# Software-pipelined final combine stage: loads and stores both on the sync queue, vector steps of neighbouring token tiles interleaved

A Trainium2 kernel in raw Bass, reviewed for correctness before it was run.

## The reference

~~~python
import jax, jax.numpy as jnp
from jax import lax
import numpy as np
D_MODEL = 1024
BATCH = 1
SEQ = 4096
DEPTH = 1
CHUNK = 64
N_META = 16
WINDOW = 128
WIN_CHUNKS = WINDOW // CHUNK
HEAD_DIM = 64
N_Q_HEADS = 8
N_KV_HEADS = 2
Q_PER_KV = N_Q_HEADS // N_KV_HEADS
ATTN_WIDTH = N_Q_HEADS * HEAD_DIM
KV_WIDTH = N_KV_HEADS * HEAD_DIM
CONV_WIDTH = D_MODEL // 2
CONV_K = 3
N_BRANCH = 2
N_GROUPS = 4
EXPERTS_PER_GROUP = 8
N_EXPERTS = N_GROUPS * EXPERTS_PER_GROUP
TOP_K = 2
EXPERT_HIDDEN = D_MODEL // 2
LN_EPS = 1e-5
NEG_INF = -1e30
IN_WIDTHS = (ATTN_WIDTH, KV_WIDTH, KV_WIDTH, CONV_WIDTH, CONV_WIDTH, CONV_WIDTH, N_BRANCH * D_MODEL)
IN_COLS = sum(IN_WIDTHS)
IN_SPLITS = tuple(int(c) for c in np.cumsum(IN_WIDTHS)[:-1])
kernel_name = "hybrid_swa_sink_shortconv_hiermoe_deepnorm"
def _layernorm(x, g, b):
    xf = x.astype(jnp.float32)
    mu = jnp.mean(xf, axis=-1, keepdims=True)
    var = jnp.mean(jnp.square(xf - mu), axis=-1, keepdims=True)
    y = (xf - mu) * lax.rsqrt(var + LN_EPS) * g.astype(jnp.float32) + b.astype(jnp.float32)
    return y.astype(x.dtype)
def _alibi_slopes():
    s = 2.0 ** (-8.0 * (np.arange(N_Q_HEADS) + 1) / N_Q_HEADS)
    return jnp.asarray(s, dtype=jnp.float32).reshape(N_KV_HEADS, Q_PER_KV)
def _alibi_bias(qpos, kpos, valid):
    dist = jnp.abs(qpos[:, :, None] - kpos[:, None, :]).astype(jnp.float32)
    bias = -_alibi_slopes()[:, :, None, None, None] * dist
    return jnp.where(valid[:, None, :], bias, NEG_INF)
def _sink_attend(q, k, v, bias, sinks):
    s = jnp.einsum('bnqkgd,bnskd->bkgnqs', q.astype(jnp.float32), k.astype(jnp.float32))
    s = s * (HEAD_DIM ** -0.5) + bias
    sink = sinks.astype(jnp.float32).reshape(N_KV_HEADS, Q_PER_KV)[None, :, :, None, None, None]
    sink = jnp.broadcast_to(sink, s.shape[:-1] + (1,))
    p = jax.nn.softmax(jnp.concatenate([s, sink], axis=-1), axis=-1)[..., :-1]
    o = jnp.einsum('bkgnqs,bnskd->bnqkgd', p, v.astype(jnp.float32))
    return o.astype(q.dtype)
def _window_attention(q, k, v, sinks):
    B, L, _ = q.shape
    S = L - N_META
    nc = S // CHUNK
    q = q.reshape(B, L, N_KV_HEADS, Q_PER_KV, HEAD_DIM)
    k = k.reshape(B, L, N_KV_HEADS, HEAD_DIM)
    v = v.reshape(B, L, N_KV_HEADS, HEAD_DIM)
    qm, km, vm = q[:, :N_META], k[:, :N_META], v[:, :N_META]
    mpos = jnp.arange(N_META)
    bias_m = _alibi_bias(mpos[None], mpos[None], jnp.ones((1, N_META), dtype=bool))
    o_meta = _sink_attend(qm[:, None], km[:, None], vm[:, None], bias_m, sinks)[:, 0]
    qr = q[:, N_META:].reshape(B, nc, CHUNK, N_KV_HEADS, Q_PER_KV, HEAD_DIM)
    kr = k[:, N_META:].reshape(B, nc, CHUNK, N_KV_HEADS, HEAD_DIM)
    vr = v[:, N_META:].reshape(B, nc, CHUNK, N_KV_HEADS, HEAD_DIM)
    shifts = list(range(WIN_CHUNKS - 1, 0, -1))
    def _band(t, tm):
        pad = ((0, 0), (0, 0), (0, 0), (0, 0), (0, 0))
        parts = [jnp.broadcast_to(tm[:, None], (B, nc, N_META, N_KV_HEADS, HEAD_DIM))]
        for j in shifts:
            parts.append(jnp.pad(t, ((0, 0), (j, 0)) + pad[2:])[:, :nc])
        parts.append(t)
        return jnp.concatenate(parts, axis=2)
    kb, vb = _band(kr, km), _band(vr, vm)
    cidx = jnp.arange(nc)[:, None]
    cpos = N_META + cidx * CHUNK + jnp.arange(CHUNK)[None]
    kpos = jnp.concatenate([jnp.broadcast_to(mpos[None], (nc, N_META))]
                           + [cpos - j * CHUNK for j in shifts] + [cpos], axis=1)
    valid = jnp.concatenate([jnp.ones((nc, N_META), dtype=bool)]
                            + [jnp.broadcast_to(cidx >= j, (nc, CHUNK)) for j in shifts]
                            + [jnp.ones((nc, CHUNK), dtype=bool)], axis=1)
    o_real = _sink_attend(qr, kb, vb, _alibi_bias(cpos, kpos, valid), sinks)
    return jnp.concatenate([o_meta.reshape(B, N_META, ATTN_WIDTH),
                            o_real.reshape(B, S, ATTN_WIDTH)], axis=1)
def _causal_depthwise_conv(u, w):
    return lax.conv_general_dilated(u, w[:, None, :].astype(u.dtype), window_strides=(1,),
                                    padding=[(CONV_K - 1, 0)],
                                    dimension_numbers=('NWC', 'WIO', 'NWC'),
                                    feature_group_count=u.shape[-1])
def _mixer(h, w_in, sinks, conv_w, w_attn_out, w_conv_out, w_o):
    proj = h @ w_in
    q, k, v, cb, cc, ch, gates = jnp.split(proj, IN_SPLITS, axis=-1)
    y_attn = _window_attention(q, k, v, sinks) @ w_attn_out
    y_conv = (cb * _causal_depthwise_conv(cc * ch, conv_w)) @ w_conv_out
    g = jax.nn.sigmoid(gates.astype(jnp.float32)).astype(h.dtype)
    g_attn, g_conv = jnp.split(g, N_BRANCH, axis=-1)
    return (g_attn * y_attn + g_conv * y_conv) @ w_o
def _hier_moe(h, w_rg, b_rg, w_re, b_re, w_gate, w_up, w_down):
    B, L, D = h.shape
    xt = h.reshape(-1, D)
    T = xt.shape[0]
    g_prob = jax.nn.softmax((xt @ w_rg + b_rg).astype(jnp.float32), axis=-1)
    g_top, g_idx = lax.top_k(g_prob, 1)
    e_logits = (xt @ w_re + b_re).astype(jnp.float32).reshape(T, N_GROUPS, EXPERTS_PER_GROUP)
    sel = jnp.broadcast_to(g_idx[:, :, None], (T, 1, EXPERTS_PER_GROUP))
    e_in = jnp.take_along_axis(e_logits, sel, axis=1)[:, 0]
    e_top, e_loc = lax.top_k(e_in, TOP_K)
    weight = g_top * jax.nn.softmax(e_top, axis=-1)
    eid = (g_idx * EXPERTS_PER_GROUP + e_loc).reshape(-1)
    tok = jnp.repeat(jnp.arange(T), TOP_K)
    order = jnp.argsort(eid)
    sizes = jnp.bincount(eid, length=N_EXPERTS).astype(jnp.int32)
    tok_s = tok[order]
    xs = xt[tok_s]
    a = jax.nn.silu(lax.ragged_dot(xs, w_gate, sizes)) * lax.ragged_dot(xs, w_up, sizes)
    ys = lax.ragged_dot(a, w_down, sizes) * weight.reshape(-1)[order][:, None].astype(h.dtype)
    out = jnp.zeros_like(xt).at[tok_s].add(ys)
    return out.reshape(B, L, D)
def setup_inputs(seed: int = 0) -> dict:
    key = jax.random.key(seed)
    ks = jax.random.split(key, 24)
    f32 = jnp.float32
    beta = (8.0 * DEPTH) ** -0.25
    nrm = lambda k, shape, s: jax.random.normal(k, shape, f32) * s
    D = D_MODEL
    col_scale = np.ones((IN_COLS,), np.float32)
    v0 = ATTN_WIDTH + KV_WIDTH
    col_scale[v0:v0 + KV_WIDTH] = beta
    w_in = nrm(ks[2], (DEPTH, D, IN_COLS), D ** -0.5) * jnp.asarray(col_scale)
    return {
        "x": nrm(ks[0], (BATCH, SEQ, D), 1.0),
        "meta_tokens": nrm(ks[1], (N_META, D), 1.0),
        "ln0_g": 1.0 + nrm(ks[3], (D,), 0.02),
        "ln0_b": nrm(ks[4], (D,), 0.02),
        "w_in": w_in,
        "attn_sinks": nrm(ks[5], (DEPTH, N_Q_HEADS), 1.0),
        "conv_w": nrm(ks[6], (DEPTH, CONV_K, CONV_WIDTH), CONV_K ** -0.5),
        "w_attn_out": nrm(ks[7], (DEPTH, ATTN_WIDTH, D), beta * ATTN_WIDTH ** -0.5),
        "w_conv_out": nrm(ks[8], (DEPTH, CONV_WIDTH, D), beta * CONV_WIDTH ** -0.5),
        "w_o": nrm(ks[9], (DEPTH, D, D), beta * D ** -0.5),
        "ln1_g": 1.0 + nrm(ks[10], (DEPTH, D), 0.02),
        "ln1_b": nrm(ks[11], (DEPTH, D), 0.02),
        "w_router_group": nrm(ks[12], (DEPTH, D, N_GROUPS), D ** -0.5),
        "b_router_group": nrm(ks[13], (DEPTH, N_GROUPS), 0.01),
        "w_router_expert": nrm(ks[14], (DEPTH, D, N_EXPERTS), D ** -0.5),
        "b_router_expert": nrm(ks[15], (DEPTH, N_EXPERTS), 0.01),
        "w_exp_gate": nrm(ks[16], (DEPTH, N_EXPERTS, D, EXPERT_HIDDEN), D ** -0.5),
        "w_exp_up": nrm(ks[17], (DEPTH, N_EXPERTS, D, EXPERT_HIDDEN), D ** -0.5),
        "w_exp_down": nrm(ks[18], (DEPTH, N_EXPERTS, EXPERT_HIDDEN, D), beta * EXPERT_HIDDEN ** -0.5),
        "ln2_g": 1.0 + nrm(ks[19], (DEPTH, D), 0.02),
        "ln2_b": nrm(ks[20], (DEPTH, D), 0.02),
    }
def reference(x, meta_tokens, ln0_g, ln0_b, w_in, attn_sinks, conv_w, w_attn_out, w_conv_out,
              w_o, ln1_g, ln1_b, w_router_group, b_router_group, w_router_expert,
              b_router_expert, w_exp_gate, w_exp_up, w_exp_down, ln2_g, ln2_b):
    alpha = (2.0 * DEPTH) ** 0.25
    B = x.shape[0]
    meta = jnp.broadcast_to(meta_tokens[None].astype(x.dtype), (B, N_META, D_MODEL))
    h = _layernorm(jnp.concatenate([meta, x], axis=1), ln0_g, ln0_b)
    for l in range(DEPTH):
        mix = _mixer(h, w_in[l], attn_sinks[l], conv_w[l], w_attn_out[l], w_conv_out[l], w_o[l])
        h = _layernorm(alpha * h + mix, ln1_g[l], ln1_b[l])
        ffn = _hier_moe(h, w_router_group[l], b_router_group[l], w_router_expert[l],
                        b_router_expert[l], w_exp_gate[l], w_exp_up[l], w_exp_down[l])
        h = _layernorm(alpha * h + ffn, ln2_g[l], ln2_b[l])
    return h[:, N_META:]
_drawn_inputs = setup_inputs
def setup_inputs(seed=0):
    import zlib
    import numpy as np
    out = dict(_drawn_inputs(seed))
    spreads = {}
    factors = {'meta_tokens': 64.0,
     'attn_sinks': 33.031,
     'b_router_group': 27.268,
     'b_router_expert': 22.361,
     'ln2_g': 8.065,
     'ln2_b': 8.377,
     'w_attn_out': 4.239}
    for name, (base, spread) in spreads.items():
        noise = np.random.default_rng([zlib.crc32(name.encode()), seed]).standard_normal(out[name].shape)
        drawn = base * np.exp(spread * noise) if base else spread * noise
        out[name] = __import__('jax').numpy.asarray(drawn.astype(out[name].dtype))
    for name, factor in factors.items():
        out[name] = (out[name] * factor).astype(out[name].dtype)
    return out
~~~

## The kernel before

This version passed the check below.

Parts that the change does not touch are left out, as marked.

~~~python
import concourse.bass as bass
from concourse import mybir
from contextlib import ExitStack
import math
FP32 = mybir.dt.float32
F32R = mybir.dt.float32r
I32 = mybir.dt.int32
ALU = mybir.AluOpType
ACT = mybir.ActivationFunctionType
AX = mybir.AxisListType.X
P = 128
ALPHA = 2.0 ** 0.25
LN_EPS = 1e-5
NEG_INF = -1e30
CHUNK = 64
HEAD = 64
HEADS = 8
PAIRS = HEADS // 2
TAPS = 3
TOK = 512
TILES = TOK // P
def hold(eng, sem, value):
    eng.wait_ge(sem, value)
    eng.nop(nofuse=True)
def layernorm_stats(v, rows, x, stats, moments, ln_step, step0, ln_moments):
    half = x.shape[1] // 2
    v.bn_stats(stats[0:rows, 0, :], x[:, 0:half])
    v.bn_stats(stats[0:rows, 1, :], x[:, half:2 * half]).then_inc(ln_step, 1)
    hold(v, ln_step, step0 + 1)
    v.bn_aggr(moments[0:rows, :], stats[0:rows, :, :]).then_inc(ln_moments, 1)
def rsqrt(po, rows, moments, rstd, minus_half, ln_rstd, count):
    po.tensor_scalar(rstd[0:rows, :], moments[0:rows, 1:2], LN_EPS, None, ALU.add).then_inc(ln_rstd, 1)
    po.wait_ge(ln_rstd, count + 1)
    po.tensor_tensor(rstd[0:rows, :], rstd[0:rows, :], minus_half[0:rows, :], ALU.pow).then_inc(ln_rstd, 1)
def mixer(nc, t, x, w_in, w_attn_out, w_conv_out, w_o, h1):
    D = x.shape[1]
    S = x.shape[0]
    KD = D // P
    BLOCKS = S // TOK
    AW = w_attn_out.shape[0]
    CW = w_conv_out.shape[0]
    KA, KC = AW // P, CW // P
    KVW = 128
    META = t["meta"].shape[0]
    PREV = META + CHUNK
    KEYS = PREV + P
# ... lines 47 to 62 left out
    N = len(strips)
    RAW = 5
# ... lines 65 to 68 left out
    UNITS = 2 * TILES
# ... lines 70 to 76 left out
    NOUT = len(outputs)
# ... lines 78 to 96 left out
    with ExitStack() as ctx:
        def sb(name, shape, dt=FP32):
            return ctx.enter_context(nc.sbuf_tensor(name, shape, dt))
        def sem(name):
            return ctx.enter_context(nc.semaphore(name))
# ... lines 102 to 155 left out
        banks = [ctx.enter_context(nc.psum_tensor(f"bank{i}", [P, TOK], FP32)) for i in range(8)]
# ... lines 157 to 159 left out
        with ExitStack() as c1, nc.Block() as block:
            def sem1(name):
                return c1.enter_context(nc.semaphore(name))
# ... lines 163 to 192 left out
            def _(po):
# ... lines 194 to 220 left out
                for n, (rows, xx) in enumerate(lns):
                    po.wait_ge(ln_moments, n + 1)
                    rsqrt(po, rows, moments, rstd, minus_half, ln_rstd, 2 * n)
                    po.wait_ge(ln_normed, n + 1)
                    po.tensor_tensor(xx, xx, g0[0:rows, :], ALU.mult).then_inc(ln_scaled, 1)
                    po.wait_ge(ln_scaled, n + 1)
                    po.tensor_tensor(xx, xx, b0[0:rows, :], ALU.add).then_inc(ln_done, 1)
            @block.vector
            def _(v):
# ... lines 230 to 234 left out
                for n, (rows, xx) in enumerate(lns):
                    v.wait_ge(meta_in if n == 0 else x_in, 16)
                    layernorm_stats(v, rows, xx, stats, moments, ln_step, n, ln_moments)
                    v.wait_ge(ln_moments, n + 1)
                    v.wait_ge(ln_rstd, 2 * n + 2)
                    v.tensor_scalar(xx, xx, moments[0:rows, 0:1], rstd[0:rows, 0:1], ALU.subtract, ALU.mult)\
                     .then_inc(ln_normed, 1)
# ... lines 242 to 245 left out
                    else:
                        for half in range(2):
# ... lines 248 to 250 left out
                            v.tensor_tensor(hT_lo[dst], tp[q % 2][:, :].rearrange("p (k c) -> p k c", k=4),
                                            hT_hi[dst].bitcast(FP32), ALU.subtract).then_inc(tp_taken_dve, 1)
                v.memset(h[:, :, :], 0.0)
                for n, (kind, i) in enumerate(meta_strips):
# ... lines 255 to 277 left out
            def _(pe):
                pe.wait_ge(ident_ready, 1)
                pe.wait_ge(ln_done, 1)
                for k in range(KD):
                    mm = pe.transpose(tp[0][:, k * META:(k + 1) * META], hm[:, k * P:(k + 1) * P],
                                      ident[0:META, 0:META])
                mm.then_inc(tp_ready, 1)
                for n in range(1, len(lns)):
                    pe.wait_ge(ln_done, n + 1)
                    for half in range(2):
                        q = 2 * (n - 1) + half
# ... lines 289 to 332 left out
        HX_AT = {WO0 + i: i for i in range(2 * TILES)}
        LNS = 2 * TILES
# ... lines 335 to 339 left out
        with nc.Block() as block:
            @block.sync
            def _(sp):
                with sp.Fori(0, BLOCKS) as b:
                    for s, (kind, i) in enumerate(strips):
# ... lines 345 to 347 left out
                        if s - 3 in LN1_AT:
                            i1 = LN1_AT[s - 3]
                            hold(sp, ln_done, b * LNS + i1 + 1)
                            sp.dma_start(h1[bass.ds(b * TOK + i1 * P, P), :], h[:, i1, :]).then_inc(h1_out[i1], 16)
                        if s - 8 in LN1_AT:
                            i1 = LN1_AT[s - 8]
                            hold(sp, h_copied, b * TILES + i1 + 1)
                            nxt = (b + 1) % BLOCKS
                            sp.dma_start(xs[:, i1, :], x[bass.ds(nxt * TOK + i1 * P, P), :]).then_inc(x_in[i1], 16)
                for i1 in range(TILES):
                    sp.wait_ge(ln_done, BLOCKS * LNS + i1 + 1)
                    sp.dma_start(h1[BLOCKS * TOK + i1 * P:BLOCKS * TOK + (i1 + 1) * P, :], h[:, i1, :])\
                      .then_inc(h1_out[i1], 16)
# ... lines 361 to 363 left out
            def _(po):
                def scale(n, i1, rows, gain, shift):
                    hold(po, ln_moments, n + 1)
                    rsqrt(po, P, moments, rstd, minus_half, ln_rstd, 2 * n)
                    po.wait_ge(ln_normed, n + 1)
                    po.tensor_tensor(rows[:, i1, :], rows[:, i1, :], gain[:, :], ALU.mult).then_inc(ln_scaled, 1)
                    po.wait_ge(ln_scaled, n + 1)
                    po.tensor_tensor(rows[:, i1, :], rows[:, i1, :], shift[:, :], ALU.add).then_inc(ln_done, 1)
                with po.Fori(0, BLOCKS) as b:
                    for i1 in range(TILES):
# ... lines 374 to 455 left out
            DVE_STEPS = 3 * UNITS + 1 + TILES + 2 * TILES + 4 * KC
            @block.vector
            def _(v):
                def layernorm(n, i1, rows):
                    layernorm_stats(v, P, rows[:, i1, :], stats, moments, ln_step, n, ln_moments)
                    v.wait_ge(ln_moments, n + 1)
                    v.wait_ge(ln_rstd, 2 * n + 2)
                    v.tensor_scalar(rows[:, i1, :], rows[:, i1, :], moments[:, 0:1], rstd[:, 0:1],
                                    ALU.subtract, ALU.mult).then_inc(ln_normed, 1)
                v.sem_inc(lo_ready, RAW)
                v.sem_inc(strip_done, 2)
# ... lines 467 to 470 left out
                with v.Fori(0, BLOCKS) as b:
# ... lines 472 to 476 left out
                    def split_lo(s):
                        v.wait_ge(hi_ready, b * N + s + 1)
                        v.tensor_tensor(w_lo[:, s % 2, :], raw[:, s % RAW, :], w_hi[:, s % 2, :].bitcast(FP32),
                                        ALU.subtract).then_inc(lo_ready, 1)
                    def output(s, part=0):
                        n = out_no[(s, part)]
# ... lines 483 to 493 left out
                    for s, (kind, i) in enumerate(strips):
# ... lines 495 to 502 left out
                        if n >= 4 and n % 2 == 0 and (n - 4) // 2 < TILES:
                            tt = (n - 4) // 2
                            v.wait_ge(oThi_ready, b * TILES + tt + 1)
                            v.tensor_tensor(oT_lo[:, :, tt * P:(tt + 1) * P],
                                            quad[3][:, :].rearrange("p (k c) -> p k c", k=KA),
                                            oT_hi[:, :, tt * P:(tt + 1) * P].bitcast(FP32),
                                            ALU.subtract).then_inc(oTlo_ready, 1)
                        if 0 <= n < UNITS:
                            tt, half = n // 2, n % 2
# ... lines 512 to 558 left out
                        if kind == "cb":
# ... lines 560 to 564 left out
                            v.tensor_tensor(zT_lo[:, i, :], work[3][:, 0:TOK], zT_hi[:, i, :].bitcast(FP32),
                                            ALU.subtract).then_inc(zlo_ready, 1)
                        if kind == "out":
                            taken_by_act(s - 1)
# ... lines 569 to 576 left out
                            v.tensor_tensor(mT_lo[:, i, :], work[2][:, 0:TOK], mT_hi[:, i, :].bitcast(FP32),
                                            ALU.subtract).then_inc(mlo_ready, 1)
                        if 1 <= n <= UNITS:
                            v.wait_ge(pT_ready, b * UNITS + n)
                            v.tensor_copy(pTb[0:PREV, (n - 1) % 2, :], tp[1][0:PREV, :]).then_inc(pTb_taken, 1)
                        if s in HX_AT:
# ... lines 583 to 586 left out
                            v.tensor_tensor(hT_lo[dst], tp[q % 2][:, :].rearrange("p (k c) -> p k c", k=4),
                                            hT_hi[dst].bitcast(FP32), ALU.subtract).then_inc(hx_lo, 1)
                        if kind == "wo" and i % 4 == 3:
                            half = i // 4
                            if half == 0:
                                v.wait_ge(h_copied, b * TILES + TILES)
                            for tt in range(TILES):
# ... lines 594 to 598 left out
                                v.scalar_tensor_tensor(out=part, in0=part, scalar=ALPHA, in1=quad[tt][:, :],
                                                       op0=ALU.mult, op1=ALU.add).then_inc(wo_taken, 1)
                    assert steps[0] == DVE_STEPS
                v.wait_ge(wo_taken, BLOCKS * 2 * TILES + 1)
# ... lines 603 to 605 left out
            def _(pe):
                def product(out, hi, lo, x_hi, x_lo, first, last):
                    pe.matmul(out, hi, x_hi, start=first, stop=False)
                    pe.matmul(out, hi, x_lo, start=False, stop=False)
                    return pe.matmul(out, lo, x_hi, start=False, stop=last)
                with pe.Fori(0, BLOCKS) as b:
                    pe.wait_ge(hx_lo, b * 2 * TILES + 1)
                    for s, (kind, i) in enumerate(strips):
# ... lines 614 to 688 left out
                        else:
# ... lines 690 to 693 left out
                            for part, (x_hi, x_lo, k0, ks) in enumerate(parts):
                                no = out_no[(s, part)]
                                pe.wait_ge(pj_taken[no % 2], b * (NOUT // 2) + no // 2 + 1)
                                for k in range(ks):
                                    w = slice((k0 + k) * P, (k0 + k + 1) * P)
                                    mm = product(pj[no % 2][:, :], w_hi[:, s % 2, w], w_lo[:, s % 2, w],
                                                 x_hi[:, k, :], x_lo[:, k, :], k == 0, k == ks - 1)
                                mm.then_inc(strip_done if part == len(parts) - 1 else branch_ready, 1)
                        if 1 <= n <= UNITS:
                            buf = (n - 1) % 2
# ... lines 704 to 714 left out
                        if s in HX_AT:
                            q = HX_AT[s]
                            pe.wait_ge(ln_done, b * LNS + TILES + q // 2 + 1)
                            if q >= 2:
                                pe.wait_ge(hx_lo, b * 2 * TILES + q)
# ... lines 720 to 723 left out
def route(nc, t, h1, keep):
    S, D = h1.shape[0] - TOK, h1.shape[1]
    KD = D // P
    NT = S // P
    G, E = t["w_rg"].shape[1], t["w_re"].shape[1]
    EG = E // G
    L = G + E
    slot1, slot2, weight1, weight2, slot_token, bounds, slot_tiles = keep
    MT = slot_tiles
    RING = 4
    assert NT % RING == 0
    with ExitStack() as ctx:
        def sb(name, shape, dt=FP32):
            return ctx.enter_context(nc.sbuf_tensor(name, shape, dt))
        def sem(name):
            return ctx.enter_context(nc.semaphore(name))
# ... lines 740 to 764 left out
        OH = 4
        hot_lo, hot_hi = sb("r_hot_lo", [P, OH, P]), sb("r_hot_hi", [P, OH, MT])
        tp = [ctx.enter_context(nc.psum_tensor(f"r_tp{i}", [P, TOK], FP32)) for i in range(2)]
        lg = [ctx.enter_context(nc.psum_tensor(f"r_lg{i}", [P, L], FP32)) for i in range(2)]
        ranks = [ctx.enter_context(nc.psum_tensor(f"r_rank{i}", [P, TOK], FP32)) for i in range(2)]
        totals = [ctx.enter_context(nc.psum_tensor(f"r_totals{i}", [P, TOK], FP32)) for i in range(2)]
# ... lines 771 to 782 left out
        with nc.Block() as block:
            @block.sync
            def _(sp):
# ... lines 786 to 790 left out
                with sp.Fori(0, NT // RING) as i:
                    for u in range(RING):
                        hold(sp, tpT_ready, i * 2 * RING + 2 * u + 2)
                        sp.dma_start(rows[:, u, :], h1[bass.ds(i * RING * P + TOK + u * P, P), :]).then_inc(rows_in[u], 16)
            @block.gpsimd
            def _(po):
# ... lines 797 to 832 left out
            def _(v):
# ... lines 834 to 844 left out
                with v.Fori(0, NT // RING) as i:
                    for u in range(RING):
# ... lines 847 to 850 left out
                        v.tensor_tensor(logits[:, bass.ds(i * RING + u, 1), :], lg[u % 2][:, :].unsqueeze(1),
                                        b_r[:, :].unsqueeze(1), ALU.add).then_inc(lg_taken, 1)
                v.wait_ge(lg_taken, NT + 2)
                v.wait_ge(tables, 5)
# ... lines 855 to 863 left out
                link(v.tensor_reduce(gmax[:, :], g_logits, AX, ALU.max))
                v.tensor_tensor(gdiff[:, :, :], g_logits, over(gmax[:, :], G), ALU.subtract).then_inc(gdiff_ready, 1)
                first_best(g_logits, gmax, G, group)
                v.wait_ge(gexp_ready, 1)
# ... lines 868 to 879 left out
                link(v.tensor_reduce(best2[:, :], inside[:, :, :], AX, ALU.max))
                v.tensor_tensor(gap[:, :], best2[:, :], best1[:, :], ALU.subtract).then_inc(gap_ready, 1)
                first_best(inside[:, :, :], best2, E, hot2)
                v.tensor_tensor(both[:, :, :], hot1[:, :, :], hot2[:, :, :], ALU.add).then_inc(both_ready, 1)
                v.wait_ge(gap_exp_ready, 1)
                link(v.tensor_scalar(weight1[:, :], gap_exp[:, :], 1.0, None, ALU.add))
# ... lines 886 to 898 left out
                link(v.tensor_scalar(tiles_f[:, :], tiles_f[:, :], 1.0, None, ALU.max))
                link(v.tensor_tensor_scan(upto[:, :], ones[:, 0:E], tiles_f[:, :], 0.0, ALU.mult, ALU.add))
                link(v.tensor_tensor(first[:, :], upto[:, :], tiles_f[:, :], ALU.subtract))
                v.tensor_copy(bounds[:, 0, :], first[:, :])
                v.tensor_copy(bounds[:, 1, :], upto[:, :])
                v.tensor_scalar(bounds[:, 2, 0:E - 1], upto[:, 0:E - 1], -1.0, None, ALU.add)
                v.memset(bounds[:, 2, E - 1:E], MT)
                v.tensor_scalar(bounds[:, 3, :], upto[:, E - 1:E].to_broadcast([P, E]), -16.0, 16.0 * MT,
                                ALU.mult, ALU.add)
                link(v.tensor_scalar(first[:, :], first[:, :], float(P), None, ALU.mult))
                for q in range(2):
                    part = slice(q * half, (q + 1) * half)
                    link(v.tensor_tensor(earlier[:, part, :], earlier[:, part, :],
                                         ranks[q][:, :].rearrange("p (t e) -> p t e", e=E), ALU.add))
                link(v.tensor_tensor(earlier[:, :, :], earlier[:, :, :],
                                     first[:, :].unsqueeze(1).to_broadcast([P, NT, E]), ALU.add))
                for q, hot in enumerate((hot1, hot2)):
                    link(v.tensor_tensor(hot[:, :, :], hot[:, :, :], earlier[:, :, :], ALU.mult))
                    link(v.tensor_reduce(slot_f[:, q, :], hot[:, :, :], AX, ALU.add))
                v.tensor_copy(slot1[:, :], slot_f[:, 0, :])
                v.tensor_copy(slot2[:, :], slot_f[:, 1, :])
                link(v.tensor_copy(slot_i[:, :, :], slot_f[:, :, :]))
                flat = slot_i[:, :, :].rearrange("p k t -> p (k t)")
                link(v.tensor_scalar(in_tile_i[:, :], flat, P - 1, None, ALU.bitwise_and))
                link(v.tensor_scalar(tile_of_i[:, :], flat, P.bit_length() - 1, None, ALU.arith_shift_right))
                v.tensor_copy(in_tile[:, :], in_tile_i[:, :]).then_inc(places_ready, 1)
                v.tensor_copy(tile_of[:, :], tile_of_i[:, :]).then_inc(places_ready, 1)
                v.wait_ge(places_ready, 2)
                for j in range(2 * NT):
                    if j >= OH:
                        v.wait_ge(hots_used, j - OH + 1)
                    v.tensor_scalar(hot_lo[:, j % OH, :], count_up[:, :], in_tile[:, j:j + 1], None, ALU.is_equal)\
                     .then_inc(lo_made, 1)
                v.wait_ge(listed_up, 1)
                v.tensor_copy(slot_token[:, :], ranks[0][:, 0:MT])
            @block.tensor
            def _(pe):
                pe.wait_ge(tables, 1)
                pe.wait_ge(weights_in, 64)
                with pe.Fori(0, NT // RING) as i:
                    for u in range(RING):
                        pe.wait_ge(rows_in[u], i * 16 + 16)
# ... lines 941 to 968 left out
def experts(nc, t, h1, ys, keep):
    D = h1.shape[1]
    E, _, F = t["w_gate"].shape
    KD, KF = D // P, F // P
    slot1, slot2, weight1, weight2, slot_token, bounds, MT = keep
    GC = KD * F // D
    CH = 3 * GC
    KC = KD // GC
    def chunk(e, c):
        if c < 2 * GC:
            w, j = (t["w_gate"], c) if c < GC else (t["w_up"], c - GC)
            return w[bass.ds(e, 1), j * KC * P:(j + 1) * KC * P, :].rearrange("o (k p) n -> p (o k) n", p=P)
        j = c - 2 * GC
        return t["w_down"][bass.ds(e, 1), j * P:(j + 1) * P, :].rearrange("o p n -> p (o n)")
    with ExitStack() as ctx:
        def sb(name, shape, dt=FP32):
            return ctx.enter_context(nc.sbuf_tensor(name, shape, dt))
        def sem(name):
            return ctx.enter_context(nc.semaphore(name))
# ... lines 988 to 998 left out
        bank = [ctx.enter_context(nc.psum_tensor(f"e_bank{i}", [P, TOK], FP32)) for i in range(8)]
# ... lines 1000 to 1015 left out
        def tiles_of(eng, e):
            return [eng.value_load(bounds[0:1, q, bass.ds(e, 1)], min_val=0, max_val=top)
                    for q, top in ((0, MT - 1), (1, MT - 1), (2, MT))]
        with nc.Block() as block:
            @block.sync
            def _(sp):
                def load(e, c):
                    dst = raw[:, c, :]
                    if c < 2 * GC:
                        dst = dst.rearrange("p (k n) -> p k n", k=KC)
                    sp.dma_start(dst, chunk(e, c)).then_inc(raw_in[c], 16)
                for c in range(CH):
                    load(0, c)
                def stores(e):
                    lo, hi, _ = tiles_of(sp, e)
                    with sp.Fori(lo, hi) as g:
                        hold(sp, y_act, g + 2)
                        hold(sp, y_dve, g + 2)
                        sp.dma_start(ys[bass.ds(g * P, P), :], y[:, :]).then_inc(y_out, 16)
                with sp.Fori(0, E - 1) as e:
                    for c in range(CH):
                        hold(sp, lo_ready, e * CH + c + 1)
                        load(e + 1, c)
                    stores(e)
                stores(E - 1)
                total = sp.value_load(bounds[0:1, 1, E - 1:E], min_val=1, max_val=MT - 1)
                hold(sp, y_out, total * 16 + 16)
            @block.gpsimd
            def _(po):
# ... lines 1045 to 1051 left out
                def gather(g):
                    hold(po, t_ready, g * 2 + 2)
                    po.tensor_copy(index[:, :], slot_token[:, bass.ds(g, 1)]).then_inc(index_set, 1)
                    hold(po, index_set, g + 1)
                    po.indirect_dma_start(out=rows[:, :], out_offset=None, in_=h1[:, :],
                                          in_offset=bass.IndirectOffsetOnAxis(ap=index[:, 0:1], axis=0))\
                      .then_inc(rows_in, 16)
                    hold(po, rows_in, g * 16 + 16)
                with po.Fori(0, total + 1) as g:
                    gather(g)
                with po.Fori(total, MT) as g:
                    po.dma_start(ys[bass.ds(g * P, P), :], filler[:, :]).then_inc(filled, 16)
                hold(po, filled, unfilled)
            @block.scalar
            def _(a):
# ... lines 1067 to 1077 left out
                evacuate(2)
                with a.Fori(0, E) as e:
                    lo, hi, swap = tiles_of(a, e)
                    a.wait_ge(up_ready, lo + 1)
# ... lines 1082 to 1084 left out
                    for c in range(2 * GC, CH):
                        split_hi(e, c)
                    with a.Fori(lo, hi) as g:
                        a.wait_ge(gate_ready, g + 1)
                        a.activation(act[:, :], gate_p[:, :], ACT.Silu).then_inc(act_ready, 1)
# ... lines 1090 to 1100 left out
            def _(v):
                def evacuate(hi_count):
                    for half in range(2):
                        v.wait_ge(t_hi, hi_count + half + 1)
                        part = slice(4 * half, 4 * half + 4)
                        v.tensor_tensor(xT_lo[:, part, :], tp[half][:, :].rearrange("p (k c) -> p k c", k=4),
                                        xT_hi[:, part, :].bitcast(FP32), ALU.subtract).then_inc(t_lo, 1)
                def split_lo(e, c):
                    v.wait_ge(hi_ready, e * CH + c + 1)
                    v.tensor_tensor(w_lo[:, c, :], raw[:, c, :], w_hi[:, c, :].bitcast(FP32), ALU.subtract)\
                     .then_inc(lo_ready, 1)
                v.sem_inc(up_ready, 1)
# ... lines 1113 to 1120 left out
                evacuate(0)
                with v.Fori(0, E) as e:
                    lo, hi, swap = tiles_of(v, e)
                    for c in range(GC, CH):
                        split_lo(e, c)
                    with v.Fori(lo, hi) as g:
                        with v.If(g == swap):
                            for c in range(GC):
# ... lines 1129 to 1134 left out
                        for j in range(KF):
                            v.wait_ge(aT_himade, g * KF + j + 1)
                            v.tensor_tensor(aT_lo[:, j, :], aT_p[j % 2][:, 0:P], aT_hi[:, j, :].bitcast(FP32),
                                            ALU.subtract).then_inc(a_ready, 1)
                        evacuate(g * 2 + 2)
                        v.wait_ge(y_ready, g * 2 + 4)
# ... lines 1141 to 1143 left out
            def _(pe):
                def product(out, hi, lo, x_hi, x_lo, first, last):
                    pe.matmul(out, hi, x_hi, start=first, stop=False)
                    pe.matmul(out, hi, x_lo, start=False, stop=False)
                    return pe.matmul(out, lo, x_hi, start=False, stop=last)
                def transposes(rows_count):
                    pe.wait_ge(rows_in, rows_count)
# ... lines 1151 to 1156 left out
                transposes(16)
                with pe.Fori(0, E) as e:
                    lo, hi, _ = tiles_of(pe, e)
                    with pe.Fori(lo, hi) as g:
                        pe.wait_ge(t_lo, g * 2 + 2)
                        pe.wait_ge(act_ready, g + 1)
# ... lines 1163 to 1174 left out
                        for q in range(KF + 1):
                            if q < KF:
                                pe.wait_ge(prod_ready, g * KF + q + 1)
                                part = slice(q * P, (q + 1) * P)
                                pe.transpose(aT_p[q % 2][:, 0:P], prod[:, part], ident[:, :]).then_inc(aT_up, 1)
                            if q:
                                j = q - 1
                                pe.wait_ge(lo_ready, e * CH + 2 * GC + j + 1)
                                pe.wait_ge(a_ready, g * KF + j + 1)
                                for half in range(2):
                                    w = slice(half * TOK, (half + 1) * TOK)
                                    mm = product(yp[half][:, :], aT_hi[:, j, :], aT_lo[:, j, :],
                                                 w_hi[:, 2 * GC + j, w], w_lo[:, 2 * GC + j, w], j == 0, j == KF - 1)
                                    if j == KF - 1:
                                        mm.then_inc(y_ready, 1)
def combine(nc, t, h1, ys, out, keep):
    S, D = out.shape
    NT = S // P
    slot1, slot2, weight1, weight2, slot_token, bounds, MT = keep
    RING = 4
    with ExitStack() as ctx:
        def sb(name, shape, dt=FP32):
            return ctx.enter_context(nc.sbuf_tensor(name, shape, dt))
        def sem(name):
            return ctx.enter_context(nc.semaphore(name))
        y1, y2 = sb("c_y1", [P, RING, D]), sb("c_y2", [P, RING, D])
        h = sb("c_h", [P, RING, D])
        gain, shift = sb("c_gain", [P, D]), sb("c_bias", [P, D])
        stats, moments, rstd = sb("c_stats", [P, 2, 6]), sb("c_moments", [P, RING, 2]), sb("c_rstd", [P, RING, 1])
        minus_half = sb("c_minus_half", [P, 1])
        index = sb("c_index", [P, RING, 2], I32)
        consts_in = sem("c_consts_in")
        h_in = [sem(f"c_h_in{i}") for i in range(RING)]
        y_in = [sem(f"c_y_in{i}") for i in range(RING)]
        stored = [sem(f"c_stored{i}") for i in range(RING)]
        index_set, summed = sem("c_index_set"), sem("c_summed")
        scaled_h, sum1 = sem("c_scaled_h"), sem("c_sum1")
        ln_step, ln_moments, ln_rstd, ln_gained, ln_done = (
            sem("c_ln_step"), sem("c_ln_moments"), sem("c_ln_rstd"), sem("c_ln_gained"), sem("c_ln_done"))
        half_set = sem("c_half_set")
        with nc.Block() as block:
            @block.sync
            def _(sp):
                sp.dma_start(gain[:, :], t["ln2_g"].unsqueeze(0).to_broadcast([P, D])).then_inc(consts_in, 16)
                sp.dma_start(shift[:, :], t["ln2_b"].unsqueeze(0).to_broadcast([P, D])).then_inc(consts_in, 16)
                with sp.Fori(0, NT // RING) as i:
                    for u in range(RING):
                        hold(sp, stored[u], i * 16 + 16)
                        sp.dma_start(h[:, u, :], h1[bass.ds(i * RING * P + TOK + u * P, P), :]).then_inc(h_in[u], 16)
            @block.scalar
            def _(a):
                with a.Fori(0, NT // RING) as i:
                    for u in range(RING):
                        a.wait_ge(h_in[u], i * 16 + 16)
                        a.activation(h[:, u, :], h[:, u, :], ACT.Copy, scale=ALPHA).then_inc(scaled_h, 1)
                        if u:
                            a.wait_ge(ln_done, i * RING + u)
                            a.dma_start(out[bass.ds(i * RING * P + (u - 1) * P, P), :], h[:, u - 1, :])\
                             .then_inc(stored[u - 1], 16)
                    a.wait_ge(ln_done, i * RING + RING)
                    a.dma_start(out[bass.ds(i * RING * P + (RING - 1) * P, P), :], h[:, RING - 1, :])\
                     .then_inc(stored[RING - 1], 16)
                for u in range(RING):
                    a.wait_ge(stored[u], (NT // RING + 1) * 16)
            @block.gpsimd
            def _(po):
                def gather(i, u):
                    n = i * RING + u
                    hold(po, summed, n + 1)
                    for q, slot in enumerate((slot1, slot2)):
                        po.tensor_copy(index[:, u, q:q + 1], slot[:, bass.ds(n, 1)]).then_inc(index_set, 1)
                    hold(po, index_set, n * 2 + 2)
                    for q, y in enumerate((y1, y2)):
                        po.indirect_dma_start(out=y[:, u, :], out_offset=None, in_=ys[:, :],
                                              in_offset=bass.IndirectOffsetOnAxis(ap=index[:, u, q:q + 1], axis=0))\
                          .then_inc(y_in[u], 16)
                def deviation(i, u):
                    n = i * RING + u
                    hold(po, ln_moments, n + 1)
                    po.tensor_scalar(rstd[:, u, :], moments[:, u, 1:2], LN_EPS, None, ALU.add).then_inc(ln_rstd, 1)
                    po.wait_ge(ln_rstd, n * 2 + 1)
                    po.tensor_tensor(rstd[:, u, :], rstd[:, u, :], minus_half[:, :], ALU.pow).then_inc(ln_rstd, 1)
                po.memset(minus_half[:, :], -0.5).then_inc(half_set, 1)
                po.wait_ge(half_set, 1)
                for u in range(RING):
                    gather(0, u)
                with po.Fori(0, NT // RING - 1) as i:
                    for u in range(RING):
                        deviation(i, u)
                        gather(i + 1, u)
                for u in range(RING):
                    deviation(NT // RING - 1, u)
            @block.vector
            def _(v):
                v.sem_inc(summed, RING)
                for u in range(RING):
                    v.sem_inc(stored[u], 16)
                v.wait_ge(consts_in, 32)
                with v.Fori(0, NT // RING) as i:
                    for u in range(RING):
                        n = i * RING + u
                        v.wait_ge(scaled_h, n + 1)
                        v.wait_ge(y_in[u], i * 32 + 32)
                        tile = bass.ds(n, 1)
                        v.scalar_tensor_tensor(out=h[:, u, :], in0=y1[:, u, :], scalar=weight1[:, tile],
                                               in1=h[:, u, :], op0=ALU.mult, op1=ALU.add).then_inc(sum1, 1)
                        v.wait_ge(sum1, n + 1)
                        v.scalar_tensor_tensor(out=h[:, u, :], in0=y2[:, u, :], scalar=weight2[:, tile],
                                               in1=h[:, u, :], op0=ALU.mult, op1=ALU.add).then_inc(summed, 1)
                        v.wait_ge(summed, n + RING + 1)
                        layernorm_stats(v, P, h[:, u, :], stats, moments[:, u, :], ln_step, n, ln_moments)
                        v.wait_ge(ln_moments, n + 1)
                        v.scalar_tensor_tensor(out=h[:, u, :], in0=h[:, u, :], scalar=moments[:, u, 0:1],
                                               in1=gain[:, :], op0=ALU.subtract, op1=ALU.mult).then_inc(ln_gained, 1)
                        v.wait_ge(ln_gained, n + 1)
                        v.wait_ge(ln_rstd, n * 2 + 2)
                        v.scalar_tensor_tensor(out=h[:, u, :], in0=h[:, u, :], scalar=rstd[:, u, 0:1],
                                               in1=shift[:, :], op0=ALU.mult, op1=ALU.add).then_inc(ln_done, 1)
def encoder_block(nc, x, meta_tokens, ln0_g, ln0_b, w_in, attn_sinks, conv_w, w_attn_out, w_conv_out, w_o,
                  ln1_g, ln1_b, w_router_group, b_router_group, w_router_expert, b_router_expert,
                  w_exp_gate, w_exp_up, w_exp_down, ln2_g, ln2_b, out):
    x2, out2 = x[0], out[0]
    S, D = x2.shape
    E = w_router_expert.shape[2]
    NT = S // P
    slot_tiles = 2 * NT + E + 1
    slot_tiles += slot_tiles % 2
    t = dict(meta=meta_tokens, ln0_g=ln0_g, ln0_b=ln0_b, ln1_g=ln1_g[0], ln1_b=ln1_b[0], ln2_g=ln2_g[0],
             ln2_b=ln2_b[0], sinks=attn_sinks[0], conv_w=conv_w[0], w_rg=w_router_group[0],
             b_rg=b_router_group[0], w_re=w_router_expert[0], b_re=b_router_expert[0],
             w_gate=w_exp_gate[0], w_up=w_exp_up[0], w_down=w_exp_down[0])
    h1 = nc.dram_tensor("h1_rows", [TOK + S, D], FP32).ap()
    ys = nc.dram_tensor("expert_rows", [slot_tiles * P, D], FP32).ap()
    mixer(nc, t, x2, w_in[0], w_attn_out[0], w_conv_out[0], w_o[0], h1)
    with ExitStack() as ctx:
        def sb(name, shape, dt=FP32):
            return ctx.enter_context(nc.sbuf_tensor(name, shape, dt))
        keep = (sb("slot1", [P, NT], I32), sb("slot2", [P, NT], I32), sb("weight1", [P, NT]),
                sb("weight2", [P, NT]), sb("slot_token", [P, slot_tiles], I32), sb("bounds", [P, 4, E], I32),
                slot_tiles)
        route(nc, t, h1, keep)
        experts(nc, t, h1, ys, keep)
        combine(nc, t, h1, ys, out2, keep)
_INS = ["x", "meta_tokens", "ln0_g", "ln0_b", "w_in", "attn_sinks", "conv_w", "w_attn_out", "w_conv_out", "w_o",
        "ln1_g", "ln1_b", "w_router_group", "b_router_group", "w_router_expert", "b_router_expert",
        "w_exp_gate", "w_exp_up", "w_exp_down", "ln2_g", "ln2_b"]
def kernel(**inputs):
    import numpy as _np
    import concourse.bacc as _bacc
    from concourse import mybir as _mybir
    from concourse.bass_utils import run_bass_kernel_spmd as _run
    nc = _bacc.Bacc("TRN2", target_bir_lowering=False, num_devices=1)
    arrays, args = {}, []
    for name in _INS:
        a = _np.ascontiguousarray(inputs[name])
        arrays[f"in_{name}_dram"] = a
        args.append(nc.dram_tensor(f"in_{name}_dram", a.shape, _mybir.dt.from_np(a.dtype), kind="ExternalInput").ap())
    shape = arrays["in_x_dram"].shape
    args.append(nc.dram_tensor("out_0_dram", shape, _mybir.dt.float32, kind="ExternalOutput").ap())
    encoder_block(nc, *args)
    r = _run(nc, [arrays], core_ids=[0])
    return r.results[0]["out_0_dram"]
~~~

## The change

The last stage (expert sum, residual, second layernorm) is reworked so the vector engine does useful work while it waits. Each trip starts the weighted sums and statistics of the next token tile between the dependent layernorm steps of the current one, with a prologue for tile 0 and an unrolled final group. Output stores move from the scalar queue to the sync queue, interleaved with the row loads, so the scalar engine only scales rows. Arithmetic per tile and the ring of four buffers stay the same.

~~~diff
--- before.py
+++ after.py
@@ -1216,27 +1216,33 @@
             @block.sync
             def _(sp):
                 sp.dma_start(gain[:, :], t["ln2_g"].unsqueeze(0).to_broadcast([P, D])).then_inc(consts_in, 16)
                 sp.dma_start(shift[:, :], t["ln2_b"].unsqueeze(0).to_broadcast([P, D])).then_inc(consts_in, 16)
-                with sp.Fori(0, NT // RING) as i:
-                    for u in range(RING):
-                        hold(sp, stored[u], i * 16 + 16)
-                        sp.dma_start(h[:, u, :], h1[bass.ds(i * RING * P + TOK + u * P, P), :]).then_inc(h_in[u], 16)
+                def load(i, u):
+                    hold(sp, stored[u], i * 16 + 16)
+                    sp.dma_start(h[:, u, :], h1[bass.ds(i * RING * P + TOK + u * P, P), :]).then_inc(h_in[u], 16)
+                def store(i, u):
+                    hold(sp, ln_done, i * RING + u + 1)
+                    sp.dma_start(out[bass.ds(i * RING * P + u * P, P), :], h[:, u, :]).then_inc(stored[u], 16)
+                for u in range(RING - 1):
+                    load(0, u)
+                with sp.Fori(0, NT // RING - 1) as i:
+                    load(i, RING - 1)
+                    for u in range(RING - 1):
+                        store(i, u)
+                        load(i + 1, u)
+                    store(i, RING - 1)
+                load(NT // RING - 1, RING - 1)
+                for u in range(RING):
+                    store(NT // RING - 1, u)
+                for u in range(RING):
+                    sp.wait_ge(stored[u], (NT // RING + 1) * 16)
             @block.scalar
             def _(a):
                 with a.Fori(0, NT // RING) as i:
                     for u in range(RING):
                         a.wait_ge(h_in[u], i * 16 + 16)
                         a.activation(h[:, u, :], h[:, u, :], ACT.Copy, scale=ALPHA).then_inc(scaled_h, 1)
-                        if u:
-                            a.wait_ge(ln_done, i * RING + u)
-                            a.dma_start(out[bass.ds(i * RING * P + (u - 1) * P, P), :], h[:, u - 1, :])\
-                             .then_inc(stored[u - 1], 16)
-                    a.wait_ge(ln_done, i * RING + RING)
-                    a.dma_start(out[bass.ds(i * RING * P + (RING - 1) * P, P), :], h[:, RING - 1, :])\
-                     .then_inc(stored[RING - 1], 16)
-                for u in range(RING):
-                    a.wait_ge(stored[u], (NT // RING + 1) * 16)
             @block.gpsimd
             def _(po):
                 def gather(i, u):
                     n = i * RING + u
@@ -1269,28 +1275,46 @@
                 v.sem_inc(summed, RING)
                 for u in range(RING):
                     v.sem_inc(stored[u], 16)
                 v.wait_ge(consts_in, 32)
-                with v.Fori(0, NT // RING) as i:
+                def sum1_of(n, i, u):
+                    v.wait_ge(scaled_h, n + 1)
+                    v.wait_ge(y_in[u], i * 32 + 32)
+                    v.scalar_tensor_tensor(out=h[:, u, :], in0=y1[:, u, :], scalar=weight1[:, bass.ds(n, 1)],
+                                           in1=h[:, u, :], op0=ALU.mult, op1=ALU.add).then_inc(sum1, 1)
+                def sum2_of(n, i, u):
+                    v.wait_ge(sum1, n + 1)
+                    v.scalar_tensor_tensor(out=h[:, u, :], in0=y2[:, u, :], scalar=weight2[:, bass.ds(n, 1)],
+                                           in1=h[:, u, :], op0=ALU.mult, op1=ALU.add).then_inc(summed, 1)
+                def stats_of(n, i, u):
+                    v.wait_ge(summed, n + RING + 1)
+                    v.bn_stats(stats[:, 0, :], h[:, u, 0:D // 2])
+                    v.bn_stats(stats[:, 1, :], h[:, u, D // 2:D]).then_inc(ln_step, 1)
+                def tile(i, u, last):
+                    n = i * RING + u
+                    after = None if last else (n + 1, i + (u + 1) // RING, (u + 1) % RING)
+                    if after:
+                        sum1_of(*after)
+                    hold(v, ln_step, n + 1)
+                    v.bn_aggr(moments[:, u, :], stats[:, :, :]).then_inc(ln_moments, 1)
+                    if after:
+                        sum2_of(*after)
+                    v.wait_ge(ln_moments, n + 1)
+                    v.scalar_tensor_tensor(out=h[:, u, :], in0=h[:, u, :], scalar=moments[:, u, 0:1],
+                                           in1=gain[:, :], op0=ALU.subtract, op1=ALU.mult).then_inc(ln_gained, 1)
+                    if after:
+                        stats_of(*after)
+                    v.wait_ge(ln_gained, n + 1)
+                    v.wait_ge(ln_rstd, n * 2 + 2)
+                    v.scalar_tensor_tensor(out=h[:, u, :], in0=h[:, u, :], scalar=rstd[:, u, 0:1],
+                                           in1=shift[:, :], op0=ALU.mult, op1=ALU.add).then_inc(ln_done, 1)
+                for step_of in (sum1_of, sum2_of, stats_of):
+                    step_of(0, 0, 0)
+                with v.Fori(0, NT // RING - 1) as i:
                     for u in range(RING):
-                        n = i * RING + u
-                        v.wait_ge(scaled_h, n + 1)
-                        v.wait_ge(y_in[u], i * 32 + 32)
-                        tile = bass.ds(n, 1)
-                        v.scalar_tensor_tensor(out=h[:, u, :], in0=y1[:, u, :], scalar=weight1[:, tile],
-                                               in1=h[:, u, :], op0=ALU.mult, op1=ALU.add).then_inc(sum1, 1)
-                        v.wait_ge(sum1, n + 1)
-                        v.scalar_tensor_tensor(out=h[:, u, :], in0=y2[:, u, :], scalar=weight2[:, tile],
-                                               in1=h[:, u, :], op0=ALU.mult, op1=ALU.add).then_inc(summed, 1)
-                        v.wait_ge(summed, n + RING + 1)
-                        layernorm_stats(v, P, h[:, u, :], stats, moments[:, u, :], ln_step, n, ln_moments)
-                        v.wait_ge(ln_moments, n + 1)
-                        v.scalar_tensor_tensor(out=h[:, u, :], in0=h[:, u, :], scalar=moments[:, u, 0:1],
-                                               in1=gain[:, :], op0=ALU.subtract, op1=ALU.mult).then_inc(ln_gained, 1)
-                        v.wait_ge(ln_gained, n + 1)
-                        v.wait_ge(ln_rstd, n * 2 + 2)
-                        v.scalar_tensor_tensor(out=h[:, u, :], in0=h[:, u, :], scalar=rstd[:, u, 0:1],
-                                               in1=shift[:, :], op0=ALU.mult, op1=ALU.add).then_inc(ln_done, 1)
+                        tile(i, u, last=False)
+                for u in range(RING):
+                    tile(NT // RING - 1, u, last=(u == RING - 1))
 def encoder_block(nc, x, meta_tokens, ln0_g, ln0_b, w_in, attn_sinks, conv_w, w_attn_out, w_conv_out, w_o,
                   ln1_g, ln1_b, w_router_group, b_router_group, w_router_expert, b_router_expert,
                   w_exp_gate, w_exp_up, w_exp_down, ln2_g, ln2_b, out):
     x2, out2 = x[0], out[0]
~~~

## The check

The check is the build for the chip, then a run in the instruction-level simulator with its race detector on. The run must end, and the outputs must be finite and agree with the reference within bounds. The ways it can end:

A. it passes
B. a data race: two accesses to the same memory (SBUF, PSUM or DRAM) that nothing orders, a PSUM bank conflict among them
C. a semaphore race: a wait that different increments can meet, or an increment or clear that is not ordered with a wait and can change what the wait sees
D. deadlock or hang: instructions wait on each other for ever, whether the build finds the cycle, the simulator stops, or the run times out
E. NaN or inf turns up in an output or on the way
F. wrong values: finite, but they differ from the reference by more than the check allows
G. a read of memory that was never written or still holds another tile's data, or an access out of bounds
H. the build refuses the kernel: no space, an operand or instruction that the hardware rules do not allow, or a check of the builder such as low-precision accumulation
I. the chip stops the program with an error

## The review, before the run

Sizes: NT = 32, RING = 4, so there are eight groups of four tiles. Only `combine` changes. Tile n = 4i + u.

**Deadlock over the reordered sync queue (most suspect).** The sync order is loads 0, 1, 2. Each trip then runs load(i,3), store(i,0), load(i+1,0), store(i,1), load(i+1,1), store(i,2), load(i+1,2), store(i,3). The vector now needs tile n+1 loaded before tile n can finish, because `sum1_of(*after)` comes before `bn_aggr`.
- store(i,0) needs tile (i,1). It was loaded in the prologue or in the previous trip, after store(i-1,1).
- store(i,1) needs tile (i,2), loaded likewise.
- store(i,2) needs tile (i,3), loaded at the top of this trip.
- store(i,3) needs tile (i+1,0), loaded after store(i,0).
- load(i,3) needs stored[3] from store(i-1,3), which is earlier in the queue.
- The tail issues load(7,3) and then four stores. Tile 31 has `last` true and looks at nothing further.

No cycle is found.

**Gpsimd against vector.** Gather n+1 is either one of the first four or follows deviation(n-3), which the vector has already passed. `ln_moments` n+1 is raised before the vector waits for `ln_rstd` 2n+2. The wait on `summed` of gather n+4, which follows deviation(n), is 4+n+1 and is met by `sum2_of` of tile n, which is already issued. This is safe.

**Counts.**
- `stored[u]` gets 16 from `v.sem_inc`, then 8 × 16 from stores, for 144. The closing wait is (8+1)·16 = 144.
- load(7,3) waits for 128 = 16 + 7·16.
- `ln_step`, `sum1`, `ln_moments`, `ln_gained` and `ln_done` each rise once per tile, 32 in all. `summed` starts at 4.
- The prologue covers tile 0. The loop looks ahead to tiles 1–28 and the unrolled tail to 29–31, so each tile is summed once.
- When u = 3, `i + (u + 1) // RING` gives i+1, so the `y_in[0]` threshold is (i+1)·32+32, which is right.

**`stats`, a single buffer now written one tile early.** `stats_of(n+1)` follows `v.wait_ge(ln_moments, n + 1)`, so `bn_aggr` of tile n has finished reading. `hold(v, ln_step, n + 1)` guards that `bn_aggr`. The first `bn_stats` has no increment of its own, as in the passing version.

**`h[:, u, :]`.** The chain is load, `h_in`, scalar scale, `scaled_h`, sum1, `sum1`, sum2, `summed`, statistics, `ln_step`, centring, `ln_gained`, final, `ln_done`, store, `stored[u]`, next load. Every link is a wait. The interleaved steps touch a different ring slot.

**`moments[:, u, :]` and `rstd[:, u, :]`.** `bn_aggr` of n+4 comes after the vector's `ln_rstd` wait for n, so gpsimd has read the moments. Gpsimd rewrites `rstd` for n+4 only after `ln_moments` n+5. That follows `scaled_h` n+5, the reload, the store and `ln_done` of tile n.

**`y1`, `y2`, `index`.** They are refilled after `summed` of the same slot, and `sum2_of` waits on `sum1` first. This is safe.

**Semaphore races.** Each `h_in[u]` and `stored[u]` has one DMA in flight at a time. `y_in[u]` takes its pair of gathers and is waited on at multiples of 32. All waits are monotonic.

**Constants.** `v.wait_ge(consts_in, 32)` still precedes the prologue.

**Build.** Integer and loop-valued `bass.ds` are both used elsewhere, in `gather(0, u)` and `gather(i + 1, u)`. Shapes and operand partitions are unchanged, no new SBUF is taken, and register expressions are about as many as before. `D` is in scope in `stats_of`. The largest look-ahead index is 28 inside the loop and 31 in the tail.

**Numerics.** The operations on each tile and their order are identical to the passing version.

Least trust goes to the sync queue's head-of-line blocking, closed above by listing each store's needs.

A 93%, B 2%, C 1.5%, D 1.5%, E 0.3%, F 0.7%, G 0.3%, H 0.6%, I 0.1%.
Forecast: A

## The result

The version passed the check.

## An earlier try

An earlier version of this change deadlocked:

~~~text
DeadlockException: Deadlock detected!
simulate(): machine quiescent with 5 timeline(s) still parked — deadlock:
  core 0 I-6208: parked on SemWait { wait: SyncWait { sync_type: semaphore, id: 245, ant_name: Some("c_stored3"), wait_mode: sem_ge_reg, wait_value: None, wait_reg: Some("SP_tmp_6174") }, receive_overhead_ns: 0 }
  core 0 I-6456: parked on SemWait { wait: SyncWait { sync_type: semaphore, id: 251, ant_name: Some("c_ln_moments"), wait_mode: sem_ge_reg, wait_value: None, wait_reg: Some("Pool_tmp_6453") }, receive_overhead_ns: 8 }
  core 0 I-6730: parked on SemWait { wait: SyncWait { sync_type: semaphore, id: 97, ant_name: Some("barrier_Pool_Activation_PE_DVE_SP_release"), wait_mode: sem_ge_imm, wait_value: Some(1), wait_reg: None }, receive_overhead_ns: 12 }
  core 0 I-6873: parked on SemWait { wait: SyncWait { sync_type: semaphore, id: 254, ant_name: Some("c_ln_done"), wait_mode: sem_ge_reg, wait_value: None, wait_reg: Some("Activation_tmp_6269") }, receive_overhead_ns: 4 }
[cut]
~~~

From that version to this one:

~~~diff
--- before.py
+++ after.py
@@ -1211,37 +1211,43 @@
         scaled_h, sum1 = sem("c_scaled_h"), sem("c_sum1")
         ln_step, ln_moments, ln_rstd, ln_gained, ln_done = (
             sem("c_ln_step"), sem("c_ln_moments"), sem("c_ln_rstd"), sem("c_ln_gained"), sem("c_ln_done"))
         half_set = sem("c_half_set")
         with nc.Block() as block:
             @block.sync
             def _(sp):
                 sp.dma_start(gain[:, :], t["ln2_g"].unsqueeze(0).to_broadcast([P, D])).then_inc(consts_in, 16)
                 sp.dma_start(shift[:, :], t["ln2_b"].unsqueeze(0).to_broadcast([P, D])).then_inc(consts_in, 16)
-                with sp.Fori(0, NT // RING) as i:
-                    for u in range(RING):
-                        hold(sp, stored[u], i * 16 + 16)
-                        sp.dma_start(h[:, u, :], h1[bass.ds(i * RING * P + TOK + u * P, P), :]).then_inc(h_in[u], 16)
+                def load(i, u):
+                    hold(sp, stored[u], i * 16 + 16)
+                    sp.dma_start(h[:, u, :], h1[bass.ds(i * RING * P + TOK + u * P, P), :]).then_inc(h_in[u], 16)
+                def store(i, u):
+                    hold(sp, ln_done, i * RING + u + 1)
+                    sp.dma_start(out[bass.ds(i * RING * P + u * P, P), :], h[:, u, :]).then_inc(stored[u], 16)
+                for u in range(RING - 1):
+                    load(0, u)
+                with sp.Fori(0, NT // RING - 1) as i:
+                    load(i, RING - 1)
+                    for u in range(RING - 1):
+                        store(i, u)
+                        load(i + 1, u)
+                    store(i, RING - 1)
+                load(NT // RING - 1, RING - 1)
+                for u in range(RING):
+                    store(NT // RING - 1, u)
+                for u in range(RING):
+                    sp.wait_ge(stored[u], (NT // RING + 1) * 16)
             @block.scalar
             def _(a):
                 with a.Fori(0, NT // RING) as i:
                     for u in range(RING):
                         a.wait_ge(h_in[u], i * 16 + 16)
                         a.activation(h[:, u, :], h[:, u, :], ACT.Copy, scale=ALPHA).then_inc(scaled_h, 1)
-                        if u:
-                            a.wait_ge(ln_done, i * RING + u)
-                            a.dma_start(out[bass.ds(i * RING * P + (u - 1) * P, P), :], h[:, u - 1, :])\
-                             .then_inc(stored[u - 1], 16)
-                    a.wait_ge(ln_done, i * RING + RING)
-                    a.dma_start(out[bass.ds(i * RING * P + (RING - 1) * P, P), :], h[:, RING - 1, :])\
-                     .then_inc(stored[RING - 1], 16)
-                for u in range(RING):
-                    a.wait_ge(stored[u], (NT // RING + 1) * 16)
             @block.gpsimd
             def _(po):
                 def gather(i, u):
                     n = i * RING + u
                     hold(po, summed, n + 1)
                     for q, slot in enumerate((slot1, slot2)):
                         po.tensor_copy(index[:, u, q:q + 1], slot[:, bass.ds(n, 1)]).then_inc(index_set, 1)
                     hold(po, index_set, n * 2 + 2)
                     for q, y in enumerate((y1, y2)):
~~~

## Which parts matter

Each of these was run through the same check:

- the change without its part at lines 1220 to 1223 (from `with sp.Fori(0, NT // RING) as i:`) of the kernel before: deadlocked ("DeadlockException: Deadlock detected! / simulate(): machine quiescent with 9 timeline(s) still parked — deadlock: /   core 0 I-6177: parked on SemWait { wait: SyncWait { sync_type: semaphore, id: 242, ant_name: Some("c_stored0"), wait_mode: sem_ge_reg, wait_value: None, wait_reg: Some("SP_tmp_6174") }, receive_overhead_ns: 0 }")
- the change without its part at lines 1230 to 1238 (from `if u:`) of the kernel before: failed with a data race ("RaceCondition: Single-core race (core 0) / WRITE(out_0_dram) without proper synchronization with prior op WRITE(out_0_dram) that updates c_stored0 to 32, but this WRITE only waited on c_stored0 >= 16. Both are SDMA packets (numbered per (queue, engine) ring, over the whole run, in the order their producers registered them): prior is packets on HWDGE queue of Activation (qActDynamicHW) engines 0,1,2,3,4,5,6,7,8,9,10,11,12,13,14,15 (#0 on engine 0); current is packets on HWDGE queue of SP (qSPDynamicHW) engines 0,1,2,3,4,5,6,7,8,9,10,11,12,13,14,15 (#1092 ")
- the change without its part at lines 1273 to 1292 (from `with v.Fori(0, NT // RING) as i:`) of the kernel before: passed the check

## Why

The riskiest place is the new look-ahead. With `sum1_of(*after)` placed before `bn_aggr`, a tile n that has a successor cannot reach `.then_inc(ln_done, 1)` until the rows of tile n+1 have been loaded and scaled. Any engine that waits for `ln_done` of tile n must therefore already have issued its share of tile n+1.

**The earlier try broke this rule.** It had the same vector code, but the stores still sat on the scalar queue.
- In trip i the scalar engine runs the four activations, with the first three stores and their `ln_done` waits among them, then `a.wait_ge(ln_done, i * RING + RING)`. Only in the next trip does it scale tile (i+1, 0).
- In `tile(i, 3)` the vector engine first runs `v.wait_ge(scaled_h, n + 1)` for the next tile, and raises `ln_done` later.

For i = 0 the scalar engine has raised `scaled_h` to 4 and waits for `ln_done` 4. The vector engine has raised `ln_done` to 3 and waits for `scaled_h` 5. Each one's increment lies behind the other's wait.

The printed timelines fit. Activation is parked on `c_ln_done`. Pool is parked on `c_ln_moments`, because `bn_aggr` of tile 3 comes after that vector wait. `c_stored3` is what the old sync loop's load of slot 3 in trip 1 needs. The vector's own line is cut off and the register thresholds are not printed.

**The passing version removes the loop in two ways.** The scalar engine now waits only on `h_in[u]`, so it can always scale a loaded tile. On sync, trip i runs `load(i, RING - 1)`, then `store(i, u)` and `load(i + 1, u)` for u = 0, 1, 2, then `store(i, RING - 1)`.
- `store(i, 0)` to `store(i, 2)` need tiles (i,1) to (i,3), all loaded earlier in the queue.
- `store(i, 3)` needs tile (i+1, 0), whose load was issued right after `store(i, 0)`.
- In the last group, tile 31 has `last` true and needs no successor.

Placing `load(i + 1, 0)` after `store(i, 3)` would rebuild the same cycle on sync (not run).

**Counts.** `stored[u]` starts at 16 and gains 8 × 16, which gives 144. This equals `(NT // RING + 1) * 16`. Look-ahead covers tiles 1–28 in the loop and 29–31 in the tail; the prologue does tile 0.

**Shared `stats`.** `stats_of(*after)` stands behind `v.wait_ge(ln_moments, n + 1)`, so `bn_aggr` of tile n has finished reading. That wait is the direct order between the read and the overwrite; whether the wait on `summed` inside `stats_of` would do alone was not run.

**Ring slots.** `hold(sp, stored[u], i * 16 + 16)` keeps a load off a slot whose store is in flight. `hold(po, summed, n + 1)` protects `y1` and `y2`.

**What the partial runs decide.**
- With the new queues and the old vector order, the check passes. The sync rewrite therefore stands alone, and the look-ahead is what makes it matter that `load(i + 1, 0)` precedes `store(i, 3)`.
- Keeping the scalar stores as well gives two writers of `out_0_dram`. The race report names an Activation store and an SP store, so the old scalar stores have to go when the sync stores come in.
- Keeping the old sync loop leaves no store anywhere, and `c_stored0` never reaches what the second load of slot 0 waits for. That run does not test the interleaving.

No run varies the load and store order within the new sync queue, or the place of `stats_of`. Those two points rest on the code.

## On a chip

The pass does not show that the overlap saves time: the Trainium skill's page "SBUF — State Buffer" says a Vector instruction with two SBUF inputs contends with a GpSimd instruction that reads SBUF, and the look-ahead runs such sums beside the GpSimd steps. Only the second `bn_stats` carries the increment that `bn_aggr` waits for, a pattern kept from the version before. No chip run is shown for either.

## The review in hindsight

The forecast of A was right. The deciding step was the sync-queue list: the review noted that "the vector now needs tile n+1 loaded before tile n can finish" and then checked each store against the loads ahead of it. The entry "store(i,3) needs tile (i+1,0), loaded after store(i,0)" closes the trip boundary. The earlier try failed at the same boundary, on the scalar queue.

There is one small gap. The sections on deadlock and on GpSimd against vector never say that the scalar engine now waits on `h_in[u]` alone. `scaled_h` is what the look-ahead first waits for, so taking the trip-end `ln_done` wait out of the scalar loop's way is as necessary as the order on sync. The review names the scalar scaling in the chain for `h`, and `scaled_h` again under `rstd`, but not in the deadlock argument. The conclusion is unaffected.

## What to carry to other kernels

When a consumer is pipelined to need tile n+1 before it finishes tile n, list every in-order queue that waits for "tile n done". Check that each has already issued its part of tile n+1, above all at the loop's trip boundary. The same vector code deadlocked with stores on the scalar queue and passed with them interleaved on sync. When stores move between engines, the old and new sites must change together: with both present the run raced, and with neither it deadlocked.
